# A change to a kernel

A Trainium2 kernel in raw Bass. Each change is traced through the code before it is run; then its result is given, and at the end why.

## The inputs

From the reference program:

~~~python
D_MODEL = 1024
BATCH = 1
SEQ = 256
DEPTH = 2
DEC_BATCH = 1
DEC_SEQ = 512
PAST_LEN = 128
GRID_W = 64
N_MIXERS = 2
EXPAND = 2
BRANCH_WIDTH = EXPAND * D_MODEL
SSD_HEAD_DIM = 64
SSD_HEADS = BRANCH_WIDTH // SSD_HEAD_DIM
SSD_GROUPS = 4
SSD_STATE = 128
SSD_CONV = 5
SSD_CHUNK = 128
SSD_CONV_DIM = BRANCH_WIDTH + 2 * SSD_GROUPS * SSD_STATE
NA_HEAD_DIM = 64
NA_HEADS = BRANCH_WIDTH // NA_HEAD_DIM
NA_KH = 8
NA_KW = 16
MEM_TOKENS = 256
MEM_HEADS = 4
MEM_HEAD_DIM = D_MODEL // MEM_HEADS
MEM_WIDTH = MEM_HEADS * MEM_HEAD_DIM
MIX_WIDTH = BRANCH_WIDTH + MEM_WIDTH
SSD_IN = MIX_WIDTH + SSD_CONV_DIM + 2 * SSD_HEADS + MEM_WIDTH
NA_IN = MIX_WIDTH + 3 * BRANCH_WIDTH + MEM_WIDTH
N_SSD_LAYERS = (DEPTH + 1) // 2
N_NA_LAYERS = DEPTH // 2
EPS = 1e-6
kernel_name = 'hybrid_ssd_natten_memory_encoder'
_drawn_inputs = setup_inputs
def setup_inputs(seed: int = 0) -> dict:
    key = jax.random.key(seed)
    ks = jax.random.split(key, 20)
    f32 = jnp.float32
    def nrm(k, shape, scale):
        return jax.random.normal(k, shape, f32) * scale
    def dt_bias(k):
        dt = jnp.exp(jax.random.uniform(k, (N_SSD_LAYERS, SSD_HEADS), f32,
                                        np.log(1e-3), np.log(1e-1)))
        return dt + jnp.log(-jnp.expm1(-dt))
    def a_log(k):
        return jnp.log(jax.random.uniform(k, (N_SSD_LAYERS, SSD_HEADS), f32, 1.0, 16.0))
    return {
        'x_prompt': nrm(ks[0], (BATCH, SEQ, D_MODEL), 1.0),
        'x_sample': nrm(ks[1], (DEC_BATCH, DEC_SEQ, D_MODEL), 1.0),
        'mem_prompt': nrm(ks[2], (BATCH, MEM_TOKENS, D_MODEL), 1.0),
        'mem_sample': nrm(ks[3], (DEC_BATCH, MEM_TOKENS, D_MODEL), 1.0),
        'pre_g': 1.0 + nrm(ks[4], (DEPTH, D_MODEL), 0.02),
        'post_g': 1.0 + nrm(ks[5], (DEPTH, D_MODEL), 0.02),
        'mem_g': 1.0 + nrm(ks[6], (DEPTH, D_MODEL), 0.02),
        'w_mem_kv': nrm(ks[7], (DEPTH, D_MODEL, 2 * MEM_WIDTH), D_MODEL ** -0.5),
        'w_out': nrm(ks[8], (DEPTH, MIX_WIDTH, D_MODEL), MIX_WIDTH ** -0.5),
        'ssd_w_in': nrm(ks[9], (N_SSD_LAYERS, D_MODEL, SSD_IN), D_MODEL ** -0.5),
        'ssd_conv_w': nrm(ks[10], (N_SSD_LAYERS, SSD_CONV, SSD_CONV_DIM), SSD_CONV ** -0.5),
        'ssd_conv_b': nrm(ks[11], (N_SSD_LAYERS, SSD_CONV_DIM), 0.02),
        'ssd_dt_bias_f': dt_bias(ks[12]),
        'ssd_dt_bias_b': dt_bias(ks[13]),
        'ssd_a_log_f': a_log(ks[14]),
        'ssd_a_log_b': a_log(ks[15]),
        'ssd_d': 1.0 + nrm(ks[16], (N_SSD_LAYERS, SSD_HEADS), 0.02),
        'ssd_norm_g': 1.0 + nrm(ks[17], (N_SSD_LAYERS, BRANCH_WIDTH), 0.02),
        'na_w_in': nrm(ks[18], (N_NA_LAYERS, D_MODEL, NA_IN), D_MODEL ** -0.5),
        'na_rpb': nrm(ks[19], (N_NA_LAYERS, NA_HEADS, 2 * NA_KH - 1, 2 * NA_KW - 1), 0.1),
    }
def setup_inputs(seed=0):
    import zlib
    import numpy as np
    out = dict(_drawn_inputs(seed))
    spreads = {}
    factors = {'mem_g': 8.0, 'ssd_d': 14.027, 'ssd_norm_g': 8.413, 'na_rpb': 22.668}
    for name, (base, spread) in spreads.items():
        noise = np.random.default_rng([zlib.crc32(name.encode()), seed]).standard_normal(out[name].shape)
        drawn = base * np.exp(spread * noise) if base else spread * noise
        out[name] = jnp.asarray(drawn.astype(out[name].dtype))
    for name, factor in factors.items():
        out[name] = (out[name] * factor).astype(out[name].dtype)
    return out
~~~

## The kernel

This version passes the check below. Parts that the changes do not touch are left out, as marked.

~~~python
from contextlib import ExitStack
import concourse.bass as bass
from concourse import mybir
P = 128
D = 1024
KC = D // P
NP_, NS = 256, 512
T = NP_ + NS
NT = T // P
MIX = 3072
INNER = 2048
CONV = 3072
HEADS = 32
# ... lines 14 to 20 left out
SPAN = [(0, NP_), (NP_, T)]
# ... lines 22 to 24 left out
    def __init__(self, start=0):
        self.base, self.k, self.start, self.per = 0, start, start, None
    def enter(self, i, per):
        self.at, self.per, self.base = self.k, per, i * per
    def leave(self, trips):
        assert self.k - self.at == self.per, (self.k - self.at, self.per)
        self.k, self.base = self.at + self.per * trips, 0
    def next(self):
        self.k += 1
# ... lines 34 to 36 left out
class Chain:
    def __init__(self, eng, sem, start=0):
        self.eng, self.sem, self.n = eng, sem, Count(start)
# ... lines 40 to 43 left out
    def wait(self, value=None):
        self.eng.wait_ge(self.sem, self.n.value if value is None else value)
    def link(self, ins):
        self.add(ins)
        self.wait()
def encoder_kernel(nc, x_prompt, x_sample, mem_prompt, mem_sample, pre_g, post_g, mem_g, w_mem_kv, w_out,
# ... lines 50 to 52 left out
    with ctx:
        ctx.enter_context(nc.allow_non_contiguous_dma(reason="small constants"))
        def sb(name, shape, dt=F32):
            return ctx.enter_context(nc.sbuf_tensor(name, shape, dt))
        def sem(name):
            return ctx.enter_context(nc.semaphore(name))
        Hh, Hl = sb("Hh", [P, KC, T], F32R), sb("Hl", [P, KC, T], F32R)
        Wraw = sb("Wraw", [P, 2, 1024])
        Wh, Wl = sb("Wh", [P, 2, 1024], F32R), sb("Wl", [P, 2, 1024], F32R)
        Mh, Ml = sb("Mh", [P, 2, T], F32R), sb("Ml", [P, 2, T], F32R)
        acc = sb("acc", [P, NT, D])
        ident, mask_u, mask_l, ones = (sb(n, [P, P]) for n in ("ident", "mask_u", "mask_l", "ones"))
# ... lines 65 to 83 stand in the diff
                kw = {names[i]: dims[i] for i in range(1, len(dims))}
                return v.rearrange(f"p ({' '.join(names)}) -> p {' '.join(names)}", **kw)
        def dram(name, shape):
            return nc.dram_tensor(name, shape, F32, kind="Internal").ap()
        x1_dram = dram("x1_dram", [T, D])
# ... lines 89 to 93 left out
        raw_landed = [sem("raw_landed0"), sem("raw_landed1")]
        w_ready, unit_done = sem("w_ready"), sem("unit_done")
        half_done, dense_free = sem("half_done"), sem("dense_free")
        out_done, out_added = sem("out_done"), sem("out_added")
        mix_ready = sem("mix_ready")
        passed = sem("passed")
        dve_c, act_c, pool_c = sem("dve_c"), sem("act_c"), sem("pool_c")
        U = {k: Count() for k in ("sp", "pool", "pe", "act", "dve")}
        HF, HD = ({k: Count() for k in ("pe", "act", "dve")} for _ in range(2))
        OF, OD = ({k: Count() for k in ("pe", "dve", "sp")} for _ in range(2))
        MX = {k: Count() for k in ("pe", "dve")}
        CH = {"dve": Count(), "act": Count(), "pool": Count()}
# ... lines 106 to 116 left out
        def load_f(sp, w, col):
            load_unit(sp, w.rearrange("(k p) c -> p k c", p=P)[:, :, col], KC)
        def load_out(sp, layer, rows):
            w = w_out[layer, rows, :].rearrange("(k p) c -> p k c", p=P)
            for h in range(2):
                load_unit(sp, w[:, :, h * 512:(h + 1) * 512], 2)
        def split_unit(pool):
            u, c = U["pool"], CH["pool"]
            s = u.k % 2
            pool.wait_ge(raw_landed[s], u.base * 8 + 16 * (u.k // 2 + 1))
            pool.wait_ge(unit_done, u.value + 1)
            settle(pool)
            pool.tensor_scalar(Wh[:, s, :], Wraw[:, s, :], 1.0, 1.0, ALU.mult, ALU.mult).then_inc(pool_c, 1)
            c.next()
            pool.wait_ge(pool_c, c.value)
            pool.tensor_tensor(Wl[:, s, :], Wraw[:, s, :], Wh[:, s, :].bitcast(F32), ALU.subtract)\
                .then_inc(w_ready, 1)
# ... lines 134 to 141 stand in the diff
            wl = Wl[:, s, :].rearrange("p (k c) -> p k c", k=KC)
# ... lines 143 to 149 stand in the diff
                if t1 == spans[-1][1]:
                    mm.then_inc(unit_done, units)
                else:
                    mm.then_inc(half_done, 1)
                    hd.next()
            for _ in range(units):
                u.next()
        def act_take(act, fns, units=1):
            u, h, hd = U["act"], HF["act"], HD["act"]
            for n, fn in enumerate(fns):
                if n < len(fns) - 1:
                    act.wait_ge(half_done, hd.value + 1)
                    hd.next()
                else:
                    for _ in range(units):
                        u.next()
                    act.wait_ge(unit_done, u.value + 2)
                fn(DB[h.k % 2]).then_inc(dense_free, 1)
                h.next()
        def take_spans(act, dst, func=ACT.Copy, scale=1.0):
            act_take(act, [lambda b: act.activation(dst[:, 0:NP_], b[:, 0:NP_], func, scale=scale),
                           lambda b: act.activation(dst[:, NP_:T], b[:, 0:NS], func, scale=scale)])
# ... lines 172 to 193 left out
        def dve_out(dve):
            u, o, od = U["dve"], OF["dve"], OD["dve"]
            for half in range(2):
                u.next()
                for i in range(NT):
                    dst = acc[:, i, half * 512:(half + 1) * 512]
                    if i < NT - 1:
                        od.next()
                        dve.wait_ge(out_done, od.value)
                    else:
                        dve.wait_ge(unit_done, u.value + 2)
                    dve.tensor_tensor(dst, A[4 + o.k % 2][:, :], dst, ALU.add).then_inc(out_added, 1)
                    o.next()
        def loop(eng, trips, counts):
            class L:
                def __enter__(s):
                    s.l = eng.Fori(0, trips)
                    i = s.l.__enter__()
                    for c, per in counts:
                        c.enter(i, per)
                    return i
                def __exit__(s, *a):
                    r = s.l.__exit__(*a)
                    if a[0] is None:
                        for c, _ in counts:
                            c.leave(trips)
                    return r
            return L()
        def setup():
            with nc.Block() as block:
                @block.gpsimd
                def _(pool):
# ... lines 226 to 232 left out
                    c.add(pool.affine_select(out=ident[:, :], in_=ident[:, :], compare_op=ALU.not_equal, fill=1.0,
                                             base=0, pattern=[[-1, P]], channel_multiplier=1))
                    c.add(pool.affine_select(out=mask_u[:, :], in_=mask_u[:, :], compare_op=ALU.is_ge, fill=0.0,
                                             base=0, pattern=[[1, P]], channel_multiplier=-1))
                    c.link(pool.affine_select(out=mask_l[:, :], in_=mask_l[:, :], compare_op=ALU.is_ge, fill=0.0,
                                              base=0, pattern=[[-1, P]], channel_multiplier=1))
                @block.tensor
                def _(pe):
                    pe.sem_inc(unit_done, 2)
                @block.scalar
                def _(act):
                    act.sem_inc(dense_free, 2)
                @block.vector
# ... lines 246 to 307 stand in the diff
            def __call__(self, H, k, i):
                return H[:, k, i * P:(i + 1) * P]
        class ByColumn:
            def rows(self, i):
                return 4 if i < 2 else 8
            def __call__(self, H, k, i):
# ... lines 314 to 341 stand in the diff
            where = InOrder() if L == 0 else ByColumn()
            def timed(x, q, out):
                if L == 0:
                    return x
# ... lines 346 to 380 stand in the diff
                        sp.dma_start(macc_dram.rearrange("(i p) c -> p i c", p=P), acc[:, :, :])\
                            .then_inc(stored, 16)
                        sp.wait_ge(stored, 16)
# ... lines 384 to 531 stand in the diff
            xtok = r(2, NT, P)
            xw = r(2, NT, P)
            bT, cT = r(T), r(T)
# ... lines 535 to 545 left out
            sd = btok[:, 0, 0:NT]
# ... lines 547 to 586 left out
            def evicted(dense):
                return half0 + 2 * (dense + 1) + 2
            def evicted_z(n):
                return evicted(dense_index(n) + (n < LAST) + group_unit(n))
            def out_unit(n):
                return unit0 + unit_index(n) + (n < LAST) + group_unit(n) + 1
            with nc.Block() as block:
# ... lines 594 to 957 left out
                def _(pe):
# ... lines 959 to 1003 left out
                    for n in range(PAIRS):
# ... lines 1005 to 1042 left out
                        if out_in(n):
                            pe_out(pe)
                    pe_out(pe)
                    pe.wait_ge(mix_ready, MX["pe"].value)
                    pe.wait_ge(sq_summed, PAIRS)
# ... lines 1048 to 1056 stand in the diff
            B = [(0, 0, 256, NP_ + 128, NP_ + 64, 0, 3), (0, 256, 256, NP_ + 256, NP_ + 192, 0, 4),
                 (1, 0, 192, NP_, NP_, 256, 2), (1, 192, 192, NP_ + 384, NP_ + 320, 448, 5),
                 (2, 0, 160, 0, 0, 640, 0), (2, 160, 160, 128, 96, 800, 1)]
            S_AT = [0, 256, 512, 704, 896, 1056]
            NSC, NM = 1216, 960
            PTS = [(0, 0, 128, 1), (0, 128, 128, 3), (1, 0, 128, 3), (1, 128, 128, 4),
# ... lines 1063 to 1067 left out
            PT = r(2, 12, P)
            nmx, nmax, sums, rinv = (r(NT, 2) for _ in range(4))
            (bm_ready, scored, max_ready, prob_ready, prob_normed, p_turned, pT_ready, pv_done,
             v_turned, v_taken, gated, hi_ready) = (
                sem("n_" + x) for x in (
# ... lines 1073 to 1083 left out
            with nc.Block() as block:
                @block.sync
                def _(sp):
                    def step(n, a, prev):
# ... lines 1088 to 1100 left out
                        if a == 0 and prev:
                            load_out(sp, 1, bass.ds(n * P - 256, 256))
                    steps(sp, [(U["sp"], 10)], step, lambda: load_out(sp, 1, slice(14 * P, 16 * P)))
                @block.gpsimd
# ... lines 1105 to 1110 stand in the diff
                                                  pattern=[[col, n], [0, rows]], channel_multiplier=part))
                    bound(0, 32, 8, 7, 8, -1)
# ... lines 1113 to 1121 left out
                    def biases(n, a, prev):
                        pool.wait_ge(bias_landed[a], (n - a) * 32 + 64)
                        if prev:
                            pool.wait_ge(max_ready, n * 2)
# ... lines 1126 to 1260 left out
                def _(pe):
# ... lines 1262 to 1266 left out
                    def score(n):
# ... lines 1268 to 1270 left out
                        for b, (bk, c0, w, q0, k0, _, _) in enumerate(B):
                            for h in range(2):
# ... lines 1273 to 1275 left out
                                if b == len(B) - 1:
                                    mm.then_inc(scored, 1)
                    def turn_p(n):
                        for h in range(2):
                            pe.wait_ge(prob_normed, n * 2 + (h + 1))
                            for j, (b, k0, w, _) in enumerate(PTS):
                                at = S_AT[b] + k0
                                mm = pe.transpose(A[3 * h + j // 4][0:w, (j % 4) * P:(j % 4 + 1) * P],
                                                  Sb[:, h, at:at + w], ident[:, :])
                            mm.then_inc(p_turned, 1)
                    def apply_v(n):
                        pe.wait_ge(pT_ready, n * 2 + 2)
                        for b, blk in enumerate(B):
                            o = blk[6]
# ... lines 1290 to 1299 stand in the diff
                        pe_dense(pe)
                        pe_dense(pe)
# ... lines 1302 to 1308 left out
                        if prev:
                            if a == 0:
                                pe_out(pe)
                            pe.wait_ge(gated, n)
                        score(n)
                    def end():
                        turn_p(15)
                        apply_v(15)
# ... lines 1317 to 1324 stand in the diff
            landed, res_landed, summed, squared, rooted, done, stored = (
                sem(n + x) for x in ("landed", "res_landed", "summed", "squared", "rooted", "done", "stored"))
            with nc.Block() as block:
                @block.sync
                def _(sp):
                    sp.dma_start(gain, post_g[L:L + 1, :].broadcast_to([P, D])).then_inc(landed, 16)
                    if L == 0:
                        sp.dma_start(macc, macc_dram.rearrange("(i p) c -> p i c", p=P)).then_inc(landed, 16)
# ... lines 1333 to 1347 left out
                def _(dve):
                    c = chain(dve, "dve")
                    if L == 0:
                        dve.wait_ge(landed, 32)
                        for i in range(NT):
                            dve.scalar_tensor_tensor(acc[:, i, :], acc[:, i, :], rssd[:, i:i + 1], macc[:, i, :],
                                                     ALU.mult, ALU.add).then_inc(summed, 1)
                    dve.wait_ge(landed, 16)
# ... lines 1356 to 1358 left out
                    for i in range(NT):
                        c.link(dve.scalar_tensor_tensor(acc[:, i, :], acc[:, i, :], rr[:, i:i + 1], gain,
                                                        ALU.mult, ALU.mult))
                        dve.tensor_tensor(acc[:, i, :], acc[:, i, :], res[:, i, :], ALU.add).then_inc(done, 1)
                @block.scalar
                def _(act):
                    for i in range(NT):
# ... lines 1366 to 1368 left out
                            act.wait_ge(squared, i)
                        act.activation(junk, acc[:, i, :], ACT.Square, accum_out=ss[:, i:i + 1]).then_inc(squared, 1)
# ... lines 1371 to 1382 stand in the diff
_OUTS = [(1, NP_, D), (1, NS, D)]
# ... lines 1384 to 1398 left out
~~~

## The check

Each version is built for the chip and then run in the instruction-level simulator with its race detector on. The run must end, and the outputs must be finite and agree with the reference within bounds. A version can fail by a data race, a semaphore race, a deadlock, NaN or inf, wrong values, a read of memory that it has not written, or a refusal by the build. The simulator fills memory that was never written with NaN and refuses most reads of bytes that still belong to an earlier tile.

## Change 1, to the kernel above

~~~diff
--- before.py
+++ after.py
@@ -65,19 +65,20 @@
         eps = sb("eps", [P, 1])
         rssd = sb("rssd", [P, NT])
         NR = 25032
-        R = sb("R", [P, NR])
+        phases = iter(range(9))
         bank = [ctx.enter_context(nc.psum_tensor(f"bank{i}", [P, 512], F32)) for i in range(8)]
         DB, A = bank[0:2], bank[2:8]
         class Region:
-            def __init__(self):
-                self.at = 0
+            def __init__(self, phase, size=NR):
+                self.at, self.size = 0, size
+                self.R = phase.enter_context(nc.sbuf_tensor(f"R{next(phases)}", [P, size], F32))
             def __call__(self, *dims):
                 n = 1
                 for d in dims:
                     n *= d
-                v = R[:, self.at:self.at + n]
+                v = self.R[:, self.at:self.at + n]
                 self.at += n
-                assert self.at <= NR, self.at
+                assert self.at <= self.size, self.at
                 if len(dims) == 1:
                     return v
                 names = "abcd"[:len(dims)]
@@ -134,8 +135,9 @@
             u.next()
         def settle(eng):
             eng.sem_inc(passed, 1)
-        def pe_dense(pe, spans=SPAN, units=1):
+        def pe_dense(pe, spans=SPAN, units=1, H=None):
             u, h, hd = U["pe"], HF["pe"], HD["pe"]
+            hh, hl = H or (Hh, Hl)
             s = u.k % 2
             pe.wait_ge(w_ready, u.value + 3)
             wh = Wh[:, s, :].rearrange("p (k c) -> p k c", k=KC)
@@ -143,7 +145,7 @@
             for t0, t1 in spans:
                 pe.wait_ge(dense_free, h.value + 1)
                 for k in range(KC):
-                    for i, (w, x) in enumerate(((wh, Hh), (wh, Hl), (wl, Hh))):
+                    for i, (w, x) in enumerate(((wh, hh), (wh, hl), (wl, hh))):
                         mm = pe.matmul(DB[h.k % 2][:, 0:t1 - t0], w[:, k, :], x[:, k, t0:t1],
                                        start=(k == 0 and i == 0), stop=(k == KC - 1 and i == 2))
                 h.next()
@@ -246,62 +248,60 @@
                 def _(dve):
                     dve.sem_inc(out_added, 2)
         class Norm:
-            def __init__(self, name, tiles, gain, where, xn, small, h_free):
-                self.tiles, self.gain, self.where, self.xn, self.h_free = tiles, gain, where, xn, h_free
+            def __init__(self, name, tiles, gain, where, xn, small, H=None):
+                self.tiles, self.gain, self.where, self.xn, self.H = tiles, gain, where, xn, H or (Hh, Hl)
                 self.ss, self.sd, self.r = small
                 self.sums, self.roots, self.normed, self.turned, self.hi, self.lo = (
                     sem(f"{name}_{x}") for x in ("sums", "roots", "normed", "turned", "hi", "lo"))
-            def act(self, act, ready=None, junk=None):
+            def act_sums(self, act, junk, ready=None, then=None):
                 n = len(self.tiles)
                 for i, x in enumerate(self.tiles):
                     if ready is not None:
-                        ready(act, i)
+                        ready(i)
                     if i:
                         act.wait_ge(self.sums, i)
                     act.activation(junk, x, ACT.Square, accum_out=self.ss[:, i:i + 1]).then_inc(self.sums, 1)
+                    if then is not None:
+                        then(i)
                 act.wait_ge(self.sums, n)
                 act.activation(self.sd[:, 0:n], self.ss[:, 0:n], ACT.Sqrt, scale=1.0 / D, bias=eps[:, 0:1])\
                     .then_inc(self.roots, 1)
-                self.h_free(act)
-                for i in range(n):
-                    for half in range(2):
-                        act.wait_ge(self.turned, 2 * i + half + 1)
-                        k = slice(4 * half, 4 * half + 4)
-                        act.activation(self.where(Hh, k, i), self.src(i, half), ACT.Copy).then_inc(self.hi, 1)
+            def act_turned(self, act, i):
+                for half in range(2):
+                    act.wait_ge(self.turned, 2 * i + half + 1)
+                    k = slice(4 * half, 4 * half + 4)
+                    act.activation(self.where(self.H[0], k, i), self.src(i, half), ACT.Copy).then_inc(self.hi, 1)
             def src(self, i, half):
                 b = A[(2 * i + half) % 4][:, :]
                 if self.where.rows is None or self.where.rows(i) is None:
                     return b.rearrange("p (k t) -> p k t", k=4)
                 return b.rearrange("p (k r c) -> p k r c", k=4, r=2)
-            def dve(self, dve, c):
+            def dve_roots(self, dve, c):
                 n = len(self.tiles)
                 dve.wait_ge(self.roots, 1)
                 c.link(dve.reciprocal(self.r[:, 0:n], self.sd[:, 0:n]))
-                def lo(i):
-                    for half in range(2):
-                        k = slice(4 * half, 4 * half + 4)
-                        dve.wait_ge(self.hi, 2 * i + half + 1)
-                        dve.tensor_tensor(self.where(Hl, k, i), self.src(i, half),
-                                          self.where(Hh, k, i).bitcast(F32), ALU.subtract).then_inc(self.lo, 1)
-                for i in range(n):
-                    if i >= 2:
-                        dve.wait_ge(self.turned, 2 * (i - 1))
-                    dve.scalar_tensor_tensor(self.xn[i % 2], self.tiles[i], self.r[:, i:i + 1], self.gain,
-                                             ALU.mult, ALU.mult).then_inc(self.normed, 1)
-                    if i >= 1:
-                        lo(i - 1)
-                lo(n - 1)
-            def pe(self, pe):
-                for i in range(len(self.tiles)):
-                    pe.wait_ge(self.normed, i + 1)
-                    for half in range(2):
-                        if 2 * i + half >= 4:
-                            pe.wait_ge(self.lo, 2 * i + half - 3)
-                        for k in range(4):
-                            kk = 4 * half + k
-                            mm = pe.transpose(A[(2 * i + half) % 4][:, k * P:(k + 1) * P],
-                                              self.xn[i % 2][:, kk * P:(kk + 1) * P], ident[:, :])
-                        mm.then_inc(self.turned, 1)
+            def dve_normed(self, dve, i):
+                if i >= 2:
+                    dve.wait_ge(self.turned, 2 * (i - 1))
+                dve.scalar_tensor_tensor(self.xn[i % 2], self.tiles[i], self.r[:, i:i + 1], self.gain,
+                                         ALU.mult, ALU.mult).then_inc(self.normed, 1)
+            def dve_low(self, dve, i):
+                for half in range(2):
+                    k = slice(4 * half, 4 * half + 4)
+                    dve.wait_ge(self.hi, 2 * i + half + 1)
+                    dve.tensor_tensor(self.where(self.H[1], k, i), self.src(i, half),
+                                      self.where(self.H[0], k, i).bitcast(F32), ALU.subtract).then_inc(self.lo, 1)
+            def pe(self, pe, i):
+                pe.wait_ge(self.normed, i + 1)
+                for half in range(2):
+                    if 2 * i + half >= 4:
+                        pe.wait_ge(self.lo, 2 * i + half - 3)
+                    for k in range(4):
+                        kk = 4 * half + k
+                        mm = pe.transpose(A[(2 * i + half) % 4][:, k * P:(k + 1) * P],
+                                          self.xn[i % 2][:, kk * P:(kk + 1) * P], ident[:, :])
+                    mm.then_inc(self.turned, 1)
+            def pe_end(self, pe):
                 pe.wait_ge(self.lo, 2 * len(self.tiles))
         class InOrder:
             rows = None
@@ -314,28 +314,30 @@
                 t0, t1 = SPAN[0] if i < 2 else SPAN[1]
                 r, i = (4, i) if i < 2 else (8, i - 2)
                 return H[:, k, t0:t1].rearrange("p k (c r) -> p k r c", r=r)[:, :, 2 * i:2 * i + 2, :]
-        def memory_phase(L):
+        def memory_phase(phase, L):
             w_in = (ssd_w_in if L == 0 else na_w_in)[0]
             q_col, z_col = (S_Q if L == 0 else N_QM), INNER
             wkv = w_mem_kv[L]
-            r = Region()
+            r = Region(phase, NR - 2 * KC * 512)
             kT, vtok = r(8, 512), r(4, D)
-            gm, gp = r(D), r(D)
             xn = [r(D), r(D)]
-            junk = xn[0]
+            gain = r(D)
             small = [r(10) for _ in range(3)]
+            nmax, psum_, pinv = r(NT), r(NT), r(NT)
             mem = r(4, D)
-            vF = [r(512), r(512)]
-            qm, zm = mem[:, 0:2, 0:T], mem[:, 2:4, 0:T]
-            prob, pT, vh = r(NT, 256), r(2, T), r(4, 256)
-            gated = r(2, T)
-            nmax, psum_, pinv = r(NT), r(NT), r(NT)
+            vF = [mem[:, 2, 0:512], mem[:, 3, 0:512]]
+            with ExitStack() as kv_only:
+                Mem_h, Mem_l = (kv_only.enter_context(nc.sbuf_tensor(f"Mem_{x}{L}", [P, KC, 512], F32R)) for x in "hl")
+            heads = ExitStack()
+            qm, zm, pT, gated = (heads.enter_context(nc.sbuf_tensor(f"{x}{L}", [P, 2, T], F32))[:, :, :]
+                                 for x in ("qm", "zm", "pT", "gated"))
+            prob = heads.enter_context(nc.sbuf_tensor(f"prob{L}", [P, NT, 256], F32))
             n = f"m{L}_"
-            in_landed = [sem(f"{n}landed{i}") for i in range(4)]
+            mem_landed = [sem(f"{n}mem_landed{i}") for i in range(2)]
+            x_landed = [sem(f"{n}x_landed{i}") for i in range(2)]
             gain_landed = sem(n + "gain_landed")
-            v_turned, v_ready, vh_ready, scored, max_ready, prob_ready, prob_normed = (
-                sem(n + x) for x in ("v_turned", "v_ready", "vh_ready", "scored", "max_ready", "prob_ready",
-                                     "prob_normed"))
+            v_turned, v_taken, scored, max_ready, prob_ready, prob_normed = (
+                sem(n + x) for x in ("v_turned", "v_taken", "scored", "max_ready", "prob_ready", "prob_normed"))
             p_turned, pT_ready, mixed, gate_ready, hi_ready = (
                 sem(n + x) for x in ("p_turned", "pT_ready", "mixed", "gate_ready", "hi_ready"))
             stored = sem(n + "stored")
@@ -346,35 +348,53 @@
                 pat = "(r c) -> {} c r" if out else "(c r) -> {} c r"
                 lead = "p f" if len(x.shape) == 3 else "p"
                 return x.rearrange(f"{lead} {pat.format(lead)}", r=(4, 8)[q])
-            kv_units = U["pe"].k + 16
-            def h_used_by_kv(eng):
-                eng.wait_ge(unit_done, kv_units + 2)
-            mem_norm = Norm(n + "nm", [mem[:, i, :] for i in range(4)], gm, InOrder(), xn, small,
-                            lambda eng: None)
-            x_norm = Norm(n + "nx", [acc[:, i, :] for i in range(NT)], gp, where, xn, small, h_used_by_kv)
-            x_norm.ss, x_norm.sd, x_norm.r = (s[:, 4:10] for s in small)
+            mem_norm = Norm(n + "nm", [mem[:, i, :] for i in range(4)], gain, InOrder(), xn, small,
+                            H=(Mem_h, Mem_l))
+            x_norm = Norm(n + "nx", [acc[:, i, :] for i in range(NT)], gain, where, xn,
+                          [s[:, 4:10] for s in small])
             group = [0, 0, 1, 1, 1, 1]
-            with nc.Block() as block:
+            unit0, half0, out0, mix0 = U["pe"].k, HF["pe"].k, OF["pe"].k, MX["pe"].k
+            TURN_X = 2
+            def q_half(h):
+                return 16 + (0 if h == 0 else 8 * h)
+            def z_half(h):
+                return 16 + 4 + 8 * h
+            def evicted(half):
+                return half0 + half + 2
+            def out_at(h):
+                return unit0 + (25, 31, 36, 38)[h]
+            def out_unit(h):
+                return out_at(h) + 2 + 2
+            with heads, nc.Block() as block:
                 @block.sync
                 def _(sp):
                     for i in range(2):
                         src = (mem_prompt if i == 0 else mem_sample)[0].rearrange("(i p) c -> p i c", p=P)
-                        sp.dma_start(mem[:, 2 * i:2 * i + 2, :], src).then_inc(in_landed[i], 16)
-                    sp.dma_start(gm, mem_g[L:L + 1, :].broadcast_to([P, D])).then_inc(gain_landed, 16)
+                        sp.dma_start(mem[:, 2 * i:2 * i + 2, :], src).then_inc(mem_landed[i], 16)
+                    sp.dma_start(gain, mem_g[L:L + 1, :].broadcast_to([P, D])).then_inc(gain_landed, 16)
                     if L == 0:
                         sp.dma_start(acc[:, 0:2, :], x_prompt[0].rearrange("(i p) c -> p i c", p=P))\
-                            .then_inc(in_landed[2], 16)
+                            .then_inc(x_landed[0], 16)
                         sp.dma_start(acc[:, 2:6, :], x_sample[0].rearrange("(i p) c -> p i c", p=P))\
-                            .then_inc(in_landed[3], 16)
-                    sp.dma_start(gp, pre_g[L:L + 1, :].broadcast_to([P, D])).then_inc(gain_landed, 16)
-                    with loop(sp, 8, [(U["sp"], 2)]) as i:
+                            .then_inc(x_landed[1], 16)
+                    for u in range(16):
+                        if u == 2:
+                            sp.wait_ge(mem_norm.normed, 4)
+                            sp.dma_start(gain, pre_g[L:L + 1, :].broadcast_to([P, D])).then_inc(gain_landed, 16)
+                        load_f(sp, wkv, slice(u * P, (u + 1) * P))
+                    def load_head(h, base):
                         for s in range(2):
-                            load_f(sp, wkv, bass.ds(i * 256 + s * P, P))
-                    with loop(sp, 4, [(U["sp"], 6)]) as i:
-                        for base in (q_col, z_col):
-                            for s in range(2):
-                                load_f(sp, w_in, bass.ds(i * 256 + (base + s * P), P))
-                        load_out(sp, L, bass.ds(i * 256 + INNER, 256))
+                            load_f(sp, w_in, slice(base + h * 256 + s * P, base + h * 256 + (s + 1) * P))
+                    load_head(0, q_col)
+                    for h in range(4):
+                        load_head(h, z_col)
+                        if h < 3:
+                            load_f(sp, w_in, slice(q_col + (h + 1) * 256, q_col + (h + 1) * 256 + P))
+                        if h:
+                            load_out(sp, L, slice(INNER + (h - 1) * 256, INNER + h * 256))
+                        if h < 3:
+                            load_f(sp, w_in, slice(q_col + (h + 1) * 256 + P, q_col + (h + 2) * 256))
+                    load_out(sp, L, slice(INNER + 768, INNER + 1024))
                     OF["sp"].k += 4 * 2 * NT
                     if L == 0:
                         sp.wait_ge(out_added, OF["sp"].value + 2)
@@ -384,148 +404,186 @@
                 @block.gpsimd
                 def _(pool):
                     chain(pool, "pool")
-                    with loop(pool, 20, [(U["pool"], 2), (CH["pool"], 2)]):
-                        for s in range(2):
-                            split_unit(pool)
+                    for _ in range(40):
+                        split_unit(pool)
                 @block.scalar
                 def _(act):
-                    mem_norm.act(act, lambda e, i: e.wait_ge(in_landed[i // 2], 16) if i % 2 == 0 else None, junk)
-                    with loop(act, 4, [(U["act"], 2), (HF["act"], 2)]) as i:
-                        for s in range(2):
-                            act_take(act, [lambda b: act.activation(
-                                kT[:, bass.ds(i * 2 + s, 1), :].rearrange("p a t -> p (a t)"), b[:, :], ACT.Copy)])
-                    with loop(act, 4, [(U["act"], 2), (HF["act"], 2)]) as i:
-                        for s in range(2):
-                            act.wait_ge(v_turned, i * 2 + (s + 1))
-                            act_take(act, [lambda b: act.activation(vF[s], b[:, :], ACT.Copy)])
-                    x_norm.act(act, (lambda e, i: e.wait_ge(in_landed[2 + i // 2 if i < 2 else 3], 16)
-                                     if i in (0, 2) else None) if L == 0 else None, junk)
-                    with loop(act, 4, [(U["act"], 6), (HF["act"], 8), (HD["act"], 4)]) as i:
-                        for s in range(2):
-                            take_spans(act, qm[:, s, :], scale=1.0 / 16)
+                    mem_norm.act_sums(act, xn[0], lambda i: act.wait_ge(mem_landed[i // 2], 16) if i % 2 == 0 else None)
+                    for i in range(4):
+                        mem_norm.act_turned(act, i)
+                    def take_k(u):
+                        act_take(act, [lambda b: act.activation(kT[:, u, :], b[:, :], ACT.Copy)])
+                    x_norm.act_sums(act, mem[:, 0, :], (lambda i: act.wait_ge(x_landed[i // 2], 16)
+                                                        if i in (0, 2) else None) if L == 0 else None,
+                                    lambda i: take_k(0) if i == 3 else None)
+                    take_k(1)
+                    for u in range(2, 8):
+                        take_k(u)
+                        x_norm.act_turned(act, u - TURN_X)
+                    for u in range(8):
+                        if u >= 2:
+                            act.wait_ge(v_turned, u - 1)
+                        act_take(act, [lambda b: act.activation(vF[u % 2], b[:, :], ACT.Copy)])
+                    def take_q(h, s):
+                        if h:
+                            act.wait_ge(scored, 3 * h)
+                        take_spans(act, qm[:, s, :], scale=1.0 / 16)
+                    for s in range(2):
+                        take_q(0, s)
+                    for h in range(4):
+                        if h:
+                            act.wait_ge(gate_ready, 3 * h)
+                            if h > 1:
+                                act.wait_ge(unit_done, out_unit(h - 2))
+                            act.activation(Mh[:, :, :], gated, ACT.Copy).then_inc(hi_ready, 1)
                         for s in range(2):
                             take_spans(act, zm[:, s, :], ACT.Silu)
                         for t in range(NT):
                             if t % 2 == 0:
-                                act.wait_ge(max_ready, i * 3 + (t // 2 + 1))
+                                act.wait_ge(max_ready, h * 3 + t // 2 + 1)
                             act.activation(prob[:, t, :], A[t // 2][:, (t % 2) * 256:(t % 2 + 1) * 256], ACT.Exp,
                                            bias=nmax[:, t:t + 1], accum_out=psum_[:, t:t + 1])\
                                 .then_inc(prob_ready, 1)
-                        act.wait_ge(p_turned, i * 3 + 1)
+                        if h < 3:
+                            take_q(h + 1, 0)
+                        if h:
+                            for _ in range(2):
+                                U["act"].next()
+                        act.wait_ge(p_turned, h * 3 + 1)
                         act.activation(pT[:, :, 0:NP_], A[3][:, :].rearrange("p (m t) -> p m t", m=2), ACT.Copy)\
                             .then_inc(pT_ready, 1)
                         for m in range(2):
-                            act.wait_ge(p_turned, i * 3 + (2 + m))
+                            act.wait_ge(p_turned, h * 3 + 2 + m)
                             act.activation(pT[:, m, NP_:T], A[4 + m][:, :], ACT.Copy).then_inc(pT_ready, 1)
-                        act.wait_ge(gate_ready, i * 3 + 3)
-                        act.activation(Mh[:, :, :], gated, ACT.Copy).then_inc(hi_ready, 1)
-                        for _ in range(2):
-                            U["act"].next()
+                        if h < 3:
+                            take_q(h + 1, 1)
+                    act.wait_ge(gate_ready, 12)
+                    act.wait_ge(unit_done, out_unit(2))
+                    act.activation(Mh[:, :, :], gated, ACT.Copy).then_inc(hi_ready, 1)
+                    for _ in range(2):
+                        U["act"].next()
                 @block.vector
                 def _(dve):
                     c = chain(dve, "dve")
-                    dve.sem_inc(v_ready, 2)
+                    dve.wait_ge(gain_landed, 16)
+                    mem_norm.dve_roots(dve, c)
+                    for i in range(4):
+                        mem_norm.dve_normed(dve, i)
+                        if i:
+                            mem_norm.dve_low(dve, i - 1)
+                    mem_norm.dve_low(dve, 3)
+                    x_norm.dve_roots(dve, c)
                     dve.wait_ge(gain_landed, 32)
-                    mem_norm.dve(dve, c)
-                    with loop(dve, 4, [(U["dve"], 0)]) as i:
-                        for s in range(2):
-                            dve.wait_ge(v_turned, i * 2 + (s + 3))
-                            dve.tensor_copy(vtok[:, :, bass.ds(i * 256 + s * P, P)],
-                                            A[s][:, :].rearrange("p (t f) -> p t f", t=4)).then_inc(v_ready, 1)
-                    for _ in range(16):
-                        U["dve"].next()
-                        HF["dve"].next()
-                    x_norm.dve(dve, c)
+                    for i in range(NT):
+                        x_norm.dve_normed(dve, i)
+                        if i:
+                            x_norm.dve_low(dve, i - 1)
+                    x_norm.dve_low(dve, NT - 1)
+                    for u in range(8):
+                        dve.wait_ge(v_turned, u + 1)
+                        dve.tensor_copy(vtok[:, :, u * P:(u + 1) * P],
+                                        A[4 + u % 2][:, :].rearrange("p (t f) -> p t f", t=4)).then_inc(v_taken, 1)
                     dve.wait_ge(x_norm.normed, NT)
                     c.link(dve.memset(acc[:, :, :], 0.0))
-                    with loop(dve, 4, [(U["dve"], 6), (OF["dve"], 12), (OD["dve"], 10), (CH["dve"], 1), (HF["dve"], 8)]) as i:
-                        dve.tensor_copy(vh, vtok[:, :, bass.ds(i * 256, 256)]).then_inc(vh_ready, 1)
+                    for h in range(4):
                         for b in range(3):
-                            dve.wait_ge(scored, i * 3 + (b + 1))
+                            dve.wait_ge(scored, h * 3 + b + 1)
                             dve.tensor_reduce(nmax[:, 2 * b:2 * b + 2],
                                               A[b][:, :].rearrange("p (t m) -> p t m", t=2),
                                               AXX, ALU.max, negate=True).then_inc(max_ready, 1)
-                        dve.wait_ge(prob_ready, i * NT + NT)
+                        dve.wait_ge(prob_ready, h * NT + NT)
                         c.link(dve.reciprocal(pinv, psum_))
                         for t in range(NT):
                             dve.tensor_scalar(prob[:, t, :], prob[:, t, :], pinv[:, t:t + 1], None, ALU.mult)\
                                 .then_inc(prob_normed, 1)
-                        for _ in range(8):
-                            HF["dve"].next()
-                        dve.wait_ge(dense_free, HF["dve"].value + 2)
-                        dve.wait_ge(mixed, i * 3 + 1)
+                        if h:
+                            U["dve"].k = out_at(h - 1)
+                            dve_out(dve)
+                        dve.wait_ge(dense_free, evicted(z_half(h) + 4))
+                        if h:
+                            dve.wait_ge(mix_ready, mix0 + h)
+                        dve.wait_ge(mixed, h * 3 + 1)
                         dve.tensor_tensor(timed(gated[:, :, 0:NP_], 0, True),
                                           timed(A[0][:, :].rearrange("p (f t) -> p f t", f=2), 0, False),
                                           timed(zm[:, :, 0:NP_], 0, False), ALU.mult).then_inc(gate_ready, 1)
                         for f in range(2):
-                            dve.wait_ge(mixed, i * 3 + (2 + f))
+                            dve.wait_ge(mixed, h * 3 + 2 + f)
                             dve.tensor_tensor(timed(gated[:, f, NP_:T], 1, True), timed(A[1 + f][:, :], 1, False),
                                               timed(zm[:, f, NP_:T], 1, False), ALU.mult).then_inc(gate_ready, 1)
-                        dve.wait_ge(hi_ready, i + 1)
+                        dve.wait_ge(hi_ready, h + 1)
                         dve.tensor_tensor(Ml[:, :, :], gated, Mh[:, :, :].bitcast(F32), ALU.subtract)\
                             .then_inc(mix_ready, 1)
-                        for _ in range(4):
-                            U["dve"].next()
-                        dve_out(dve)
+                    U["dve"].k = out_at(3)
+                    dve_out(dve)
+                    U["dve"].k, HF["dve"].k = unit0 + 40, half0 + 48
                 @block.tensor
                 def _(pe):
-                    mem_norm.pe(pe)
-                    pe.sem_inc(v_turned, 2)
+                    for i in range(4):
+                        mem_norm.pe(pe, i)
+                    mem_norm.pe_end(pe)
                     kv = [(0, 512)]
-                    with loop(pe, 4, [(U["pe"], 2), (HF["pe"], 2)]):
+                    for u in range(8):
+                        pe_dense(pe, kv, H=(Mem_h, Mem_l))
+                        if u >= TURN_X:
+                            x_norm.pe(pe, u - TURN_X)
+                    for u in range(8):
+                        pe_dense(pe, kv, H=(Mem_h, Mem_l))
+                        pe.wait_ge(dense_free, HF["pe"].value + 2)
+                        if u >= 2:
+                            pe.wait_ge(v_taken, u - 1)
+                        for t in range(4):
+                            mm = pe.transpose(A[4 + u % 2][:, t * P:(t + 1) * P], vF[u % 2][:, t * P:(t + 1) * P],
+                                              ident[:, :])
+                        mm.then_inc(v_turned, 1)
+                    x_norm.pe_end(pe)
+                    for s in range(2):
+                        pe_dense(pe)
+                    for h in range(4):
                         for s in range(2):
-                            pe_dense(pe, kv)
-                    with loop(pe, 4, [(U["pe"], 2), (HF["pe"], 2)]) as i:
-                        for s in range(2):
-                            pe_dense(pe, kv)
-                            pe.wait_ge(dense_free, HF["pe"].value + 2)
-                            pe.wait_ge(v_ready, i * 2 + (s + 1))
-                            for t in range(4):
-                                mm = pe.transpose(A[s][:, t * P:(t + 1) * P], vF[s][:, t * P:(t + 1) * P],
-                                                  ident[:, :])
-                            mm.then_inc(v_turned, 1)
-                    pe.wait_ge(v_ready, 10)
-                    x_norm.pe(pe)
-                    with loop(pe, 4, [(U["pe"], 6), (HF["pe"], 8), (HD["pe"], 4), (OF["pe"], 12), (OD["pe"], 10),
-                                      (MX["pe"], 1)]) as i:
-                        pe_dense(pe)
-                        pe_dense(pe)
-                        pe.wait_ge(dense_free, HF["pe"].value + 2)
+                            pe_dense(pe)
+                        pe.wait_ge(dense_free, evicted(z_half(h)))
+                        if h:
+                            pe.wait_ge(gate_ready, 3 * h)
                         for t in range(NT):
                             for k in range(2):
                                 mm = pe.matmul(A[t // 2][:, (t % 2) * 256:(t % 2 + 1) * 256],
                                                qm[:, k, t * P:(t + 1) * P],
-                                               kT[:, bass.ds(i * 2 + k, 1), group[t] * 256:(group[t] + 1) * 256]
-                                               .rearrange("p a t -> p (a t)"), start=(k == 0), stop=(k == 1))
+                                               kT[:, h * 2 + k, group[t] * 256:(group[t] + 1) * 256],
+                                               start=(k == 0), stop=(k == 1))
                             if t % 2:
                                 mm.then_inc(scored, 1)
-                        pe_dense(pe)
-                        pe_dense(pe)
+                        if h < 3:
+                            pe_dense(pe)
+                        if h:
+                            pe_out(pe)
                         pe.wait_ge(out_added, OF["pe"].value + 2)
                         for t in range(NT):
-                            pe.wait_ge(prob_normed, i * NT + (t + 1))
+                            pe.wait_ge(prob_normed, h * NT + t + 1)
                             for m in range(2):
                                 out = A[3][:, m * 256 + t * P:m * 256 + (t + 1) * P] if t < 2 else \
                                     A[4 + m][:, (t - 2) * P:(t - 1) * P]
                                 mm = pe.transpose(out, prob[:, t, m * P:(m + 1) * P], ident[:, :])
                                 if t == 1 and m == 1 or t == NT - 1:
                                     mm.then_inc(p_turned, 1)
-                        pe.wait_ge(vh_ready, i + 1)
-                        pe.wait_ge(pT_ready, i * 3 + 3)
+                        if h < 3:
+                            pe_dense(pe)
+                        pe.wait_ge(pT_ready, h * 3 + 3)
+                        pe.wait_ge(v_taken, 8)
+                        v = vtok[:, :, h * 256:(h + 1) * 256]
                         for f in range(2):
                             for m in range(2):
-                                mm = pe.matmul(A[0][:, f * 256:(f + 1) * 256], vh[:, m, f * P:(f + 1) * P],
+                                mm = pe.matmul(A[0][:, f * 256:(f + 1) * 256], v[:, m, f * P:(f + 1) * P],
                                                pT[:, m, 0:NP_], start=(m == 0), stop=(m == 1))
                         mm.then_inc(mixed, 1)
                         for f in range(2):
                             for m in range(2):
-                                mm = pe.matmul(A[1 + f][:, :], vh[:, 2 + m, f * P:(f + 1) * P],
+                                mm = pe.matmul(A[1 + f][:, :], v[:, 2 + m, f * P:(f + 1) * P],
                                                pT[:, m, NP_:T], start=(m == 0), stop=(m == 1))
                             mm.then_inc(mixed, 1)
-                        pe_out(pe)
-        def ssd_phase():
+                    pe_out(pe)
+        def ssd_phase(phase):
             w_in = ssd_w_in[0]
-            r = Region()
+            r = Region(phase)
             raw = r(2, T + 6)
             conv = r(2, T + 2)
             xs = r(2, T)
@@ -1048,9 +1106,9 @@
                     for i in range(NT):
                         mm = pe.matmul(A[0][:, i:i + 1], sqsum[:, i * P:(i + 1) * P], ones[:, 0:1], start=True, stop=True)
                     mm.then_inc(summed, 1)
-        def attention_phase():
+        def attention_phase(phase):
             w_in = na_w_in[0]
-            r = Region()
+            r = Region(phase)
             qF, kF, vF, z, y = (r(T) for _ in range(5))
             V_FROM = [NP_ + t for t in (0, 64, 128, 192, 320, 384)] + [0, 96, 128]
             vT = r(len(V_FROM), P)
@@ -1105,6 +1163,7 @@
                 def _(pool):
                     c = chain(pool, "pool")
                     c.link(pool.memset(mask, 0.0))
+                    c.link(pool.memset(PT[:, :, 8:12, :], 0.0))
                     def bound(c0, n, rows, base, col, part):
                         m = mask[:, c0:c0 + n * rows].rearrange("p (j r) -> p j r", r=rows)
                         c.link(pool.affine_select(out=m, in_=m, compare_op=ALU.is_ge, fill=NEG, base=base,
@@ -1290,10 +1349,10 @@
                             bk, c0 = (0, (o - 2) * P) if o >= 2 else (1, o * P)
                             js = [j for j in range(12) if PTS[j][0] == b]
                             for j in js:
-                                w, t = PTS[j][2:]
+                                t = PTS[j][3]
                                 for h in range(2):
                                     f = slice(64 * h, 64 * h + 64)
-                                    mm = pe.matmul(A[bk][f, c0:c0 + P], vT[0:w, t, f], PT[0:w, h, j, :],
+                                    mm = pe.matmul(A[bk][f, c0:c0 + P], vT[:, t, f], PT[:, h, j, :],
                                                    start=(j == js[0]), stop=(j == js[1]))
                         mm.then_inc(pv_done, 1)
                     def step(n, a, prev):
@@ -1317,8 +1376,8 @@
                         pe_out(pe)
                     steps(pe, [(U["pe"], 10), (HF["pe"], 16), (HD["pe"], 8), (OF["pe"], 12), (OD["pe"], 10),
                                (MX["pe"], 1)], step, end)
-        def post_phase(L):
-            r = Region()
+        def post_phase(phase, L):
+            r = Region(phase)
             macc, res, gain, junk = r(NT, D), r(NT, D), r(D), r(D)
             ss, sd, rr = r(NT), r(NT), r(NT)
             n = f"p{L}_"
@@ -1371,12 +1430,10 @@
                     act.wait_ge(squared, NT)
                     act.activation(sd, ss, ACT.Sqrt, scale=1.0 / D, bias=eps[:, 0:1]).then_inc(rooted, 1)
         setup()
-        memory_phase(0)
-        ssd_phase()
-        post_phase(0)
-        memory_phase(1)
-        attention_phase()
-        post_phase(1)
+        for run in (lambda phase: memory_phase(phase, 0), ssd_phase, lambda phase: post_phase(phase, 0),
+                    lambda phase: memory_phase(phase, 1), attention_phase, lambda phase: post_phase(phase, 1)):
+            with ExitStack() as phase:
+                run(phase)
 _INS = ["x_prompt", "x_sample", "mem_prompt", "mem_sample", "pre_g", "post_g", "mem_g", "w_mem_kv", "w_out",
         "ssd_w_in", "ssd_conv_w", "ssd_conv_b", "ssd_dt_bias_f", "ssd_dt_bias_b", "ssd_a_log_f", "ssd_a_log_b",
         "ssd_d", "ssd_norm_g", "na_w_in", "na_rpb"]
~~~

### Trace

1. The diff in order.
- `R` becomes a per-phase tensor made inside `Region`, with a `size`.
- `pe_dense` takes `H`, a pair of stationary sources.
- `Norm` is cut into per-tile methods; `h_free` goes.
- `memory_phase`: one `gain` for two gains, `Mem_h/Mem_l` scoped by `kv_only`, `qm, zm, pT, gated, prob` in `heads`, `vF` in `mem` tiles 2 and 3, V turned through A[4], A[5], heads unrolled, `pe_out` one head late.
- `attention_phase`: memset of `PT[:, :, 8:12, :]`, and `vT`/`PT` read over all 128 partitions.
- The driver opens one `ExitStack` per phase.

2. Space. `Region(phase, NR - 2*KC*512)` is 25032 - 8192 = 16840 floats. Use: kT 4096, vtok 4096, xn 2048, gain 1024, small 30, three `r(NT)` 18, mem 4096, total 15408. It fits. `Mem_h/l` take 2*4096 = 8192 floats, so both make exactly the old NR. `kv_only` closes at once, so `heads` is allocated over the same bytes: qm, zm, pT, gated 4*1536 = 6144, prob 1536, total 7680, below 8192. No growth over the old 25032.

3. Does the overlay of heads on Mem race? The first write is `qm` by ACT in `take_q(0, s)`, after `unit_done` for dense unit 17. Matmuls complete in program order, so all K/V reads of Mem are done. The other Mem accesses, `act_turned` and `dve_low` of mem_norm, precede `pe_end`, which PE waited for. `zm`, `prob`, `pT` and `gated` come later still. Closed.

4. Loads and units. SP: 16 kv, 2 for q0. h=0: z 2, q1 1, none, q1 1; h=1: z 2, q 1, out 2, q 1; h=2 the same; h=3: z 2, out 2; last out 2. Total 16+2+4+6+6+4+2 = 40, matching Pool's 40. PE: q0 16,17; z0 18,19; q1a 20; q1b 21; z1 22,23; q2a 24; out0 25,26; q2b 27; z2 28,29; q3a 30; out1 31,32; q3b 33; z3 34,35; out2 36,37; out3 38,39. `out_at` = 25, 31, 36, 38 agrees. SP order at h=1: z 22,23, q 24, out 25,26, q 27 agrees.

5. ACT's unit counter. h=0: q0 makes 18, z 20, q1a 21, no skip, q1b 22. h=1: z 24, q2a 25, skip 2 to 27, q2b 28. h=2: z 30, q 31, skip 33, q 34. h=3: z 36, skip 38, final skip 40. Each `act_take` waits its own unit. Halves: 16 kv, then 2 per unit for 16 units = 48 total, matching `HF["dve"].k = half0 + 48`. HD is not set on DVE; in the old code the DVE list for memory likewise lacked HD.

6. `evicted`. `q_half(h)` is unused. `z_half(0)` = 20: halves 16-19 are q0, z0 is 20-23. `evicted(20)` = half0+22: `dense_free` starts at 2, so 20 evictions are complete, q0 taken. For h=1, q1 halves are 24-27 and z1 starts at 28; `z_half(1)` = 28. h=2: q2 32-35, z2 36. Right. DVE waits `evicted(z_half+4)`, all z taken. `act_take` for later halves may raise it further; ge holds. A semaphore race is not involved, since ACT alone increments.

7. Could q(h+1) overwrite `qm` before the scores read it? `take_q(h, s)` waits `scored >= 3*h`: the scores of head h-1. Closed. `zm` for h is written after ACT waited `gate_ready >= 3*h`. `pT` of head h is written after `p_turned`; mixed of head h-1 preceded in PE order, complete before. `prob` of h is written by ACT after `max_ready`, which follows `scored` of h, after the transposes of h-1 in PE order. Closed.

8. A banks. Scores of h write A[0..2] after `gate_ready >= 3h`, so DVE's reads are done. A[0..2] exp reads precede `prob_normed`, which precedes mixed. Out units use A[4], A[5]: `pe_out` at h=1 follows head 0's transposes read by ACT at `pT_ready` 3, which PE waited for. Transposes of h wait `out_added >= OF+2`, all additions done. `dve_out` for h-1 sits before gate and after prob norm of h, so DVE reaches it without waiting on the transposes. Closed.

9. Deadlock at h=1. PE: z1, scores, q2a, `pe_out(0)`. q2a's eviction needs ACT after exp, then `take_q(2,0)` waits `scored` 6. `mix_ready` for out0 comes from DVE's h=0 end, needing `hi_ready` 1, issued by ACT at the start of h=1 after `gate_ready` 3. PE's z1 needs dense_free from ACT: q1b taken at the end of h=0 and z1 after `Mh`. ACT's `Mh` at h=1 needs only DVE. For h=2 ACT waits `out_unit(0)` = unit0+25+4 = 29: `unit_done` starts at 2, so 27 units are complete, 0..26. Out0 is issued before. `pe_out` increments as 2 units. Closed. h=3 waits `out_unit(1)` = 35, units to 32; issued before mixed of h=2. The final waits `out_unit(2)` = 40: units to 37, issued in h=3. `Ml` is written by DVE after `hi_ready`. Closed.

10. Split ring: Pool reuses `Wh` slot s when unit u-2 is done. PE order equals load order, and an out pair takes one slot per unit: 25 and 26. Pool 26 needs unit 24 done. Closed.

11. Norm interleave. `x_norm.act_sums` writes junk `mem[:,0,:]`; mem tile 0 was read by mem_norm sums and DVE normed, closed by ACT having waited `turned` 8 in `act_turned`. `xn[0]` junk precedes `roots`. `vF` in mem 2 and 3: read by normed 2, 3, likewise complete. `small` 4:10 is separate from 0:4. `gain` reload: SP waits normed >= 4, and DVE waits 32. The first `gain_landed` wait of 16 is met only by the first DMA, as the second is issued after normed. `acc` in L=1 comes from the preceding block.

12. x_norm against banks. `pe(0)` in `x_norm` writes A[0], A[1] while mem_norm's A readers ended at `pe_end`. `H` is `Hh` itself: written while kv reads Mem, free. PE for x tile i waits `lo` 2i+half-3. ACT `take_k(u)` then turned u-2; PE dense u then x_norm u-2: PE needs normed i+1, from DVE after `x_norm.roots`, after sums 5, with take_k(0) inside sums at i=3; PE dense(0) and (1) do not need more than two DB halves. For u=2 PE waits dense_free of half 0, taken. Closed. DVE order normed(i), low(i-1): normed(2) waits turned 2. Fine.

13. V: A[4+u%2] transposes. `vF[u%2]` rewrite at u>=2 waits `v_turned >= u-1`, unit u-2 turned. PE waits dense_free full for the unit just issued, that is the vF copy. `v_taken >= u-1` frees A. DVE tensor_copy waits u+1. `xn` unaffected. x_norm uses only A[0..3]. `acc` memset follows `x_norm.normed`; ACT's acc reads of sums preceded `roots`. `pe.wait_ge(v_taken, 8)` precedes vtok reads. DVE's `x_norm.pe_end` is waited before scores write A[0]; PE needs lo 12. Closed. A[3..5] in h=0: the transposes write A[4], A[5] after `prob_normed` 1, behind `v_taken` in DVE order.

14. Is first-head `prob`'s bank pairing read-safe: ACT reads A[t//2] while DVE reduces A[b]? `max_ready` per bank orders them, as before; PE scores into other banks.

15. Attention: the old read was `vT[0:w, t, f]`, `PT[0:w, h, j, :]`; now all 128. `PTS` j 8-11 have w below 128 presumably (the windows of 192 and 160), and the visible ones up to j=3 have w=128 or so with (0,0,128,1),(0,128,128,3),(1,0,128,3),(1,128,128,4)? The six keys windows resolve it: `B` widths 256, 256, 192, 192, 160, 160 cut into 128-wide pieces give eight wide and four narrow ones, twelve in all. The lookup `js = [j for j in range(12) if PTS[j][0] == b]` is written for a table not grouped strictly by block, and 8:12 is exactly the count of narrow pieces. The rest of `PTS` and the copy into `PT` are left out.

16. Who writes the rest of the `PT` rows? Pool's linked memset zeroes 8:12 before the mask work. Softmax scores need the mask, and `prob_normed`, `p_turned` and the `PT` copies come after, so the zeroing is ordered through `bm_ready` as far as printed. `vT` pieces span 128 tokens each (`V_FROM` last entries NP_+384 to T and 128 to 256), so all rows hold finite data. Zero times finite adds nothing.

17. Weighing. No failing step was found. The riskiest new access is the widened `PT[:, h, j, :]` read, closed by `pool.memset(PT[:, :, 8:12, :], 0.0)` provided the unseen copies write only the w rows. The next is `heads` over `Mem_h/Mem_l`, closed by ACT's `unit_done` wait in `act_take`. The forecast is a pass.

Verdict before the run: it passes the check (chance of passing: 82 in 100).

### Result

The version passed the check. It also gave the right result on a Trainium2 chip.

## Why change 1 passed

A near version failed with a data race:

~~~text
PsumBankConflict: PSUM bank conflict (core 0): DVE READ(bank7) and the earlier PE WRITE(bank7) both use PSUM bank 7, partitions 0-31, and nothing orders them: the earlier instruction is PE instruction #1008 and engine DVE is only synchronized with PE instructions through #1002.
Prior Instruction I-2117 :  PE Matmult out=[dt.float32@bank7_set:[[512, 128], [1, 512]]] in=[dt.float32r@Wl_set+1536:[[2048, 128], [1, 512]], dt.float32r@Mh_set+1408:[[1536, 128], [1, 128]]] start_tensor_calc=False stop_tensor_calc=True tile_size=(128, 128) tile_position=(0, 0)  update:S[unit_done]++1
[cut]
~~~

From that version to this one:

~~~diff
--- before.py
+++ after.py
@@ -362,6 +362,8 @@
             def evicted(half):
                 return half0 + half + 2
+            def out_at(h):
+                return unit0 + (25, 31, 36, 38)[h]
             def out_unit(h):
-                return unit0 + 16 + (18 if h == 3 else 10 + 6 * h if h < 2 else 20) + 2
+                return out_at(h) + 2 + 2
             with heads, nc.Block() as block:
                 @block.sync
@@ -496,5 +498,5 @@
                                 .then_inc(prob_normed, 1)
                         if h:
-                            U["dve"].k = out_unit(h - 1) - 4
+                            U["dve"].k = out_at(h - 1)
                             dve_out(dve)
                         dve.wait_ge(dense_free, evicted(z_half(h) + 4))
@@ -512,5 +514,5 @@
                         dve.tensor_tensor(Ml[:, :, :], gated, Mh[:, :, :].bitcast(F32), ALU.subtract)\
                             .then_inc(mix_ready, 1)
-                    U["dve"].k = out_unit(3) - 4
+                    U["dve"].k = out_at(3)
                     dve_out(dve)
                     U["dve"].k, HF["dve"].k = unit0 + 40, half0 + 48
~~~

The place most easily broken is `dve_out` after heads are unrolled. Its last tile waits `dve.wait_ge(unit_done, u.value + 2)`, so `U["dve"].k` must be the exact out unit before each call.

PE's out pairs are units 25-26, 31-32, 36-37 and 38-39, which is `(25, 31, 36, 38)[h]`. Head 0's first half then waits for 25+1+2 = 28 relative to `unit0`. With the initial 2, that means units 0..25 are complete. The code decides this: a threshold must count the unit that writes the bank.

The near version set `out_unit(h - 1) - 4`, or 24, 30 and 34, and 32 for `out_unit(3) - 4`. Head 0's wait was 27, met before unit 25 finished. The message fits: DVE reads bank7, which is `A[5]`, tile 5, while PE #1008, which increments `unit_done`, is unordered. DVE is synchronized only through #1002, six matmuls earlier, which is one tile: the previous `out_done`. Weight slot 1 and `Mh_set+1408` (768+640) also fit an odd out unit and tile 5; that it is head 0's unit 25 is likely.

The old `out_unit(0)` was 28, which leaves out unit 26, the last reader of `Mh`; the new 29 counts it. That shortfall made no second race: at h=2 ACT first waits `gate_ready` 6, which DVE reaches only after `mixed` of head 1, and PE issues those matmuls after unit 26. The PSUM page forbids two engines in one bank and quadrant together.

The trace in hindsight. The forecast was right. Step 4 decided it: its unit table confirms `out_at`, and step 9 confirms `out_unit` as 29, 35 and 40. No step computed the last-tile wait in `dve_out`, where the near version failed; step 17 ranked other places higher.

Step 1, "a pair of stationary sources": `H` supplies the moving operand `x`, and the weights `w` are stationary. Step 3, "after `unit_done` for dense unit 17": the first `qm` write waits `half_done` for the first span of unit 16. Step 17 repeats it with "ACT's `unit_done` wait". Step 12, "after sums 5": `roots` follows `sums` 6. Step 13, "DVE's `x_norm.pe_end`": PE runs it.

Steps 15 and 16 rest on the left-out rest of `PTS`, the `PT` and `vT` copies and the `bm_ready` waits. The pass settles those doubts for the simulator, and the chip gave the right result.

To carry over. When a loop is unrolled and a consumer's counter is assigned from a table, list the producer's unit order and check, for every head, that each final wait counts the unit that writes the bank and each reuse wait counts the last unit that reads the buffer.
